# A change to a kernel

A Trainium2 kernel in raw Bass. Each change is traced through the code before it is run; then its result is given, and at the end why.

## The inputs

From the reference program:

~~~python
D_MODEL = 1024
BATCH = 1
SEQ = 512
DEPTH = 2
GLA_HEADS = 4
GLA_DK = 64
GLA_DV = 128
GLA_RANK = 16
GLA_TAU = 16.0
GLA_CHUNK = 64
DIFF_HEADS = 4
DIFF_DH = 64
DIFF_DV = 2 * DIFF_DH
Q_BLOCK = 128
A_QK = GLA_HEADS * GLA_DK
A_V = GLA_HEADS * GLA_DV
B_QK = DIFF_HEADS * 2 * DIFF_DH
B_V = DIFF_HEADS * DIFF_DV
EVEN_IN = 2 * A_QK + 2 * A_V + GLA_RANK + 2 * B_QK + B_V
EVEN_MIX = A_V + B_V
DIL_PATTERNS = ((128, 1), (512, 4), (2048, 16))
DIL_GROUPS = 3
DIL_HEADS = 4
DIL_DH = 128
ODD_IN = DIL_GROUPS * 3 * DIL_HEADS * DIL_DH
ODD_MIX = DIL_HEADS * DIL_DH
D_FF = 2816
CONV_W = 3
EPS = 1e-6
N_EVEN = (DEPTH + 1) // 2
N_ODD = DEPTH // 2
GRID_W = 64
CTX_LEN = 256
HEAD_DIM = 64
ATTN_WIDTH = D_MODEL // 2
N_Q_HEADS = ATTN_WIDTH // HEAD_DIM
N_KV_HEADS = 2
Q_GROUP = N_Q_HEADS // N_KV_HEADS
KV_WIDTH = N_KV_HEADS * HEAD_DIM
ATTN_SCALE = HEAD_DIM ** -0.5
ROPE_THETA = 10000.0
POOL_WINDOWS = (2, 4, 8, 16)
POOL_WIDTH = D_MODEL - ATTN_WIDTH
CHUNK = 128
N_MOD = 9
def setup_inputs(seed=0):
    out = dict(first_inputs(seed))
    for name, value in second_inputs(seed + 1).items():
        if name != "x":
            out[name + "_2"] = value
    return out
def setup_inputs(seed=0):
    import zlib
    import numpy as np
    out = dict(_drawn_inputs(seed))
    spreads = {}
    factors = {'norm_ffn': 2.999,
     'ev_b_a': 2.961,
     'ev_gla_gain': 6.311,
     'ev_dq_gain': 4.566,
     'ev_dk_gain': 4.969,
     'ev_lq1': 6.184,
     'ev_lk1': 8.0,
     'ev_diff_gain': 4.793,
     'od_q_gain': 8.0,
     'od_k_gain': 8.0,
     'ffn_conv_b': 6.192,
     'ctx_2': 8.0,
     'c_ctx_2': 4.253,
     'b_mod_2': 5.589,
     'norm_g_2': 3.245,
     'qk_norm_g_2': 8.0,
     'pool_scale_2': 8.0,
     'v_norm_g_2': 21.575,
     'b_sp_2': 31.081,
     'ev_lq2': 8.0,
     'ev_lk2': 8.0}
    for name, (base, spread) in spreads.items():
        noise = np.random.default_rng([zlib.crc32(name.encode()), seed]).standard_normal(out[name].shape)
        drawn = base * np.exp(spread * noise) if base else spread * noise
        out[name] = __import__('jax').numpy.asarray(drawn.astype(out[name].dtype))
    for name, factor in factors.items():
        out[name] = (out[name] * factor).astype(out[name].dtype)
    return out
~~~

## The kernel

This version passes the check below. Parts that the changes do not touch are left out, as marked.

~~~python
from contextlib import ExitStack
import numpy as np
import concourse.bass as bass
from concourse import mybir
F32 = mybir.dt.float32
F32R = mybir.dt.float32r
U32 = mybir.dt.uint32
ALU = mybir.AluOpType
ACT = mybir.ActivationFunctionType
AX_X = mybir.AxisListType.X
P = 128
D = 1024
DC = D // P
S = 512
TT = S // P
CTX = 256
FF = 2816
FC = FF // P
SLAB = 2048
WPOOL = 512
HW = SLAB // 2
# ... lines 22 to 28 left out
PLAN = {}
# ... lines 30 to 40 left out
HALVED = {"cffn0": ("even_out", 0, "conv0"), "mix1": ("conv0", 30, "odd_in0"), "cffn1": ("odd_out", 0, "conv1"),
# ... lines 42 to 48 left out
HS = S // 2
IN_CLASSES = ("mix1",)
def pool_part(s):
    first, count = PLAN["ctx_ffn"]
    return WPOOL // 2 if first <= s < first + count else WPOOL
def half_cols(norm, row, a):
    if norm not in IN_CLASSES:
# ... lines 56 to 64 left out
SUMS = {n: [(c, 0, S) for c in range(4)] + [(c, a, a + HS) for a in (0, HS) for c in range(4, 8)] if n in HALVED
        else [(c, 0, TOKENS[n]) for c in range(8)] for n in NORM}
UNITS = {n: [(c, a, a + HS) for a in range(0, TOKENS[n], HS) for c in range(8)] for n in NORM}
# ... lines 68 to 76 left out
HALVED_AT = {NORM_ROUND[n]: HALVED[n][:2] for n in HALVED}
# ... lines 78 to 94 left out
PC = {}
# ... lines 96 to 105 left out
KE_GLA, KE_SCAN, NEVEN = 0, 128, 640
# ... lines 107 to 117 left out
def build(nc, w_rank, stream, mod_stream, c_rows, params, xT, ctxT, keep, k_even, k_odd, k_a, w_a2, pool_w, w_spT, b_sp, out):
    def ts(i, n):
        return bass.ts(i, n)
    with ExitStack() as es:
        def sb(name, shape, dt=F32):
            return es.enter_context(nc.sbuf_tensor(name, shape, dt))
        def sem(name):
            return es.enter_context(nc.semaphore(name))
# ... lines 126 to 132 left out
        h_hi = sb("h_hi", [P, DC, S], F32R)
        h_lo = sb("h_lo", [P, DC, S], F32R)
        raw = sb("raw", [P, 2, SLAB])
        whi = sb("whi", [P, 2, SLAB], F32R)
        wlo = sb("wlo", [P, 2, SLAB], F32R)
        stg_r, sq_r = scope([("stg_r", [P, 2, S], F32R), ("sq_r", [P, 2, S], F32R)])
        stg = sb("stg", [P, 2, S])
        sq = sb("sq", [P, 2, S])
        ss = sb("ss", [P, S])
        rstd = sb("rstd", [P, 2, S])
# ... lines 143 to 150 left out
        small = sb("small", [P, 64])
# ... lines 152 to 155 left out
        ones = kp[:, KC_ONES:KC_ONES + P]
# ... lines 157 to 172 left out
        oq, okk, ov, ko, ko_r, oP, oW, oWT, oo = scope([
# ... lines 174 to 184 left out
        pairs = [es.enter_context(nc.psum_tensor(f"banks{i}", [P, 2, 512], F32)) for i in range(4)]
        flat = [p_[:].rearrange("p b n -> p (b n)") for p_ in pairs]
        bank = [pairs[i // 2][:, i % 2, :] for i in range(8)]
        acc = [[bank[0], bank[1]], [bank[2], bank[3]]]
        aux = bank[4:8]
        raw_loaded = [sem("raw_loaded0"), sem("raw_loaded1")]
        whi_done = sem("whi_done")
        whi_half = sem("whi_half")
# ... lines 193 to 197 left out
        hi_done = sem("hi_done")
        lo_done = sem("lo_done")
# ... lines 200 to 214 left out
        act_step = sem("act_step")
# ... lines 216 to 230 left out
            return {k: sem(f"{n}_{k}") for k in ("scores", "negmax", "probs", "weights", "turned", "copied", "mixed",
                                                 "taken")}
        def hn_sems(n):
            return {k: sem(f"{n}_{k}") for k in ("sq", "hi", "lo", "stat", "rstd", "out")}
        sem_diff, sem_odd, sem_a = att_sems("diff"), att_sems("odd"), att_sems("rope")
        hn = hn_sems("hn")
        HN, PARTS = {}, {}
# ... lines 238 to 249 left out
        gla = {k: sem(f"gla_{k}") for k in ("la", "abs", "b", "eb", "kk", "turned", "copied", "kv", "state", "att",
                                            "masked", "out", "taken", "lastdiff")}
# ... lines 252 to 255 left out
        DIFF_U = [(hd, t) for hd in range(4) for t in range(TT)]
        ODD_U = [(hh, r) for hh in range(2) for r in range(4)]
        A_U = [(j + 4 * g, t) for j in range(4) for t in range(TT) for g in range(2)]
        def slab_of(name, i=0):
            return PLAN[name][0] + i
        def x_ready(e, norm, c, first_half=False):
# ... lines 262 to 283 left out
        def projections_taken(e, name):
            n = ("even_in", "odd_in0", "odd_in1", "a_in2").index(name) + 1
            e.wait_ge(evac_act, n)
            e.wait_ge(evac_dve, n)
        block = es.enter_context(nc.Block())
        @block.sync
        def _(sp):
# ... lines 291 to 305 left out
            first = slab_of("conv1", 8)
# ... lines 307 to 315 left out
        def _(pe):
            mm = nc.tensor.matmul
            def slab_split(s):
                pe.wait_ge(whi_done, s + 1)
                pe.wait_ge(wlo_done, s + 1)
                pe.wait_ge(wlo_pool_done, s + 1)
# ... lines 322 to 338 left out
            def stat(norm, k):
                cnt = len(SUMS[norm]) - 1
# ... lines 341 to 377 left out
            def halved(norm, a_hi, a_lo, K, split0, after={}):
                s0 = slab_of(*HALVED[norm][:2])
                for i in range(2):
                    slab_out(s0 + i, (s0 + i) % 2, a_hi, a_lo, K, S, split0=split0 if i == 0 else None,
                             after=after if i == 0 else {})
# ... lines 383 to 454 left out
            def last_round(name, T, after=None):
                s = slab_of(name, 30)
                for i in range(4):
                    slab_out(s + i, (s + i) % 2, mid_hi[:, 0], mid_lo[:, 0], 6, T,
                             split0=SPLIT[name][0] + 16 if i == 0 else None)
                    if after and i == 0:
                        stat(after, 0)
            def last_halved(name, norm):
                halved(norm, mid_hi[:, 0], mid_lo[:, 0], 6, SPLIT[name][0] + 16)
            def head_stats(name, tiles, width, T=S):
                for i in tiles:
                    n = HN[name][0] + i
                    o = aux[n % 2][:, 0:T]
                    if n not in PARTS:
                        pe.wait_ge(hn["sq"], n + 1)
                        mm(o, mean_of[width], sq[:, n % 2, 0:T], start=True, stop=True).then_inc(hn["stat"], 1)
                        continue
                    pe.wait_ge(hn["hi"], PARTS[n] + 1)
# ... lines 473 to 484 stand in the diff
                    for b in range(nblocks(n)):
                        last = nc.tensor.transpose(aux[b // 4][:, (b % 4) * P:(b % 4) * P + P],
                                                   w_ap[:, n % 2, b * P:(b + 1) * P], ident)
                    last.then_inc(sems["turned"], 1)
# ... lines 489 to 495 stand in the diff
                        score(n + 2)
                    turn(n)
                    if n > n0:
                        mixed(n - 1)
                mixed(end - 1)
# ... lines 501 to 507 left out
            mm(aux[2][:, 0:2], ones, small[:, 0:2], start=True, stop=True).then_inc(lam_sem["sum"], 1)
# ... lines 509 to 531 left out
            def gla_att(p):
# ... lines 533 to 535 left out
                else:
                    pe.wait_ge(gla["taken"], 2)
# ... lines 538 to 567 left out
            for i in range(5, 11):
                slab_out(s + i, (s + i) % 2, h_hi, h_lo, DC, S, after=steps[i])
                if i >= 8:
                    head_stats("qk", [2 * i - 16, 2 * i - 15], 64)
            slab_tokens(s + 11, (s + 11) % 2, toks, after={0: lambda: gla_out(1)})
# ... lines 573 to 580 stand in the diff
                for c in range(2):
                    mask(dst[c][:, t * P:(t + 1) * P], causal_r[:])
                for c in range(2):
                    last = onto_mask(dst[c][:, 0:(t + 1) * P], bq[64 * c:64 * c + 64, hd, t * P:(t + 1) * P],
                                     bk[64 * c:64 * c + 64, hd, 0:(t + 1) * P])
                return last
            def diff_mix(n):
                hd, t = DIFF_U[n]
                if t == 0 and hd >= 2:
                    pe.wait_ge(sem_diff["taken"], hd - 1)
                for b in range(t + 1):
# ... lines 592 to 598 stand in the diff
            last_halved("conv0", "mix1")
            for ps in range(2):
                s = slab_of(f"odd_in{ps}")
                for i in range(6):
                    if ps or i >= 2:
                        slab_out(s + i, (s + i) % 2, h_hi, h_lo, DC, S)
                    if i:
                        head_stats(f"odd{ps}", [2 * i - 2, 2 * i - 1], 128)
                for g in range(3):
# ... lines 608 to 614 stand in the diff
                    mask(dst[0], ko_r[:, KO_NEAR + r * S:KO_NEAR + (r + 1) * S])
                    mask(dst[1][:, 0:2 * P], ko_r[:, KO_G1:KO_G1 + 2 * P])
                    onto_mask(dst[0], oq[:, hh, r * P:(r + 1) * P], okk[:, hh, :])
                    for g in (1, 2):
                        last = onto_mask(dst[1][:, (g - 1) * P:g * P], oq[:, 2 * g + hh, r * P:(r + 1) * P],
                                         okk[:, 2 * g + hh, r * P:(r + 1) * P])
                    return last
                def odd_mix(n):
                    hh, r = ODD_U[n % 8]
                    if r == 0 and n // 4 >= 2:
                        pe.wait_ge(stg_ready, SPLIT["odd"][0] + n // 4 - 1)
                    o = aux[2 + hh % 2][:, r * P:(r + 1) * P]
                    for b in range(6):
                        v = ov[:, 0, b, hh * P:(hh + 1) * P] if b < 4 else ov[:, b - 3, r, hh * P:(hh + 1) * P]
# ... lines 629 to 635 stand in the diff
            ffn("ctx_ffn", CTX, split_h=SPLIT["ctx0"][0], middle="m00")
            last_round("ctx_ffn", CTX)
            pe.wait_ge(m00_hi, 16)
            pe.wait_ge(m00_lo, 16)
            ffn("ffn00", S, middle="ctx1")
# ... lines 641 to 659 left out
            def rotate(i):
                pe.wait_ge(hn["out"], HN["a"][0] + i + 1)
                if i >= 2:
                    pe.wait_ge(rope["done"], i - 1)
                src = qa[:, i, :] if i < 4 else kall[:, CTX:]
                mm(aux[2 + i % 2][:], ka[:, KA_ROT:KA_ROT + P], src, start=True, stop=True).then_inc(rope["rot"], 1)
# ... lines 666 to 693 left out
            pe.wait_ge(hn["out"], HN["ctx"][0] + 1)
# ... lines 695 to 704 left out
                            last.then_inc(sem_a["scores"], 1)
# ... lines 706 to 763 left out
            slab_out(s + 7, (s + 7) % 2, h_hi, h_lo, DC, S,
                     after={2: lambda: c_mixes(0, 4), 5: lambda: c_mix(4), 7: lambda: c_mixes(5, 8)})
            halved("m12", h_hi, h_lo, DC, SPLIT["c"][0])
            ffn("ffn11", S, lead=2)
            last_round("ffn11", S)
        @block.scalar
        def _(act):
            step = [0]
            def link(ins):
                step[0] += 1
# ... lines 774 to 785 stand in the diff
                if k == 0:
                    if STAT_AT[norm]:
                        act.wait_ge(stat_done, STAT_AT[norm])
                    dst = ss[:, a:b]
                else:
                    if k >= 3:
                        act.wait_ge(sum_done, SUM_AT[norm] + k - 2)
                    dst = sq[:, k % 2, a:b]
                A(dst, res[TOKENS[norm]][:, c, a:b], ACT.Square).then_inc(sq_ready, 1)
            def split_extra(s):
                act.wait_ge(raw_loaded[s % 2], 16 * (s // 2 + 1))
                A(w_hi(s)[:, 0:HW], raw[:, s % 2, 0:HW], ACT.Copy).then_inc(whi_half, 1)
                A(w_hi(s)[:, HW:], raw[:, s % 2, HW:], ACT.Copy).then_inc(whi_done, 1)
# ... lines 799 to 805 left out
            def inverse(name, k=0):
                a, b = (0, TOKENS[name]) if name not in HALVED else (k * HS, k * HS + HS)
                act.wait_ge(stat_done, STAT_AT[name] + k + 1)
                if hn_count[0]:
                    act.wait_ge(hn["out"], hn_count[0])
                r = rstd[:, RSTD_SLOT[name], a:b]
                inv_rms(aux[0][:, a:b], r, r).then_inc(rstd_ready, 1)
            def unit_hi(norm, u):
# ... lines 814 to 818 left out
                if shift is None:
                    A(dst, y, ACT.Copy).then_inc(hi_done, 1)
                else:
                    A(dst, y, ACT.Identity, bias=shift).then_inc(hi_done, 1)
            def halved(norm, then=None):
                s0 = slab_of(*HALVED[norm][:2])
                for i in range(2):
                    split_next(s0 + i)
                    square(norm, 2 * i)
                    square(norm, 2 * i + 1)
                split_extra(s0 + 4)
# ... lines 830 to 838 stand in the diff
                for u in range(4):
                    unit_hi(norm, u)
                square(norm, 10)
                square(norm, 11)
                for u in range(4, 8):
# ... lines 844 to 850 left out
            def split_hi(n, dst, T=S):
                act.wait_ge(stg_ready, n + 1)
                A(dst, stg[:, n % 2, 0:T], ACT.Copy).then_inc(hi_done, 1)
            def head_square(n, src, T=S):
                if n >= 2:
                    act.wait_ge(hn["stat"], n - 1)
                A(sq[:, n % 2, 0:T], src, ACT.Square).then_inc(hn["sq"], 1)
                if n in PARTS:
                    act.wait_ge(hn["sq"], n + 1)
                    A(sq_hi(n, T), sq[:, n % 2, 0:T], ACT.Copy).then_inc(hn["hi"], 1)
            def head_inverse(n, T=S):
                act.wait_ge(hn["stat"], n + 1)
                if n >= 2:
                    act.wait_ge(hn["out"], n - 1)
                r = rstd[:, n % 2, 0:T]
                inv_rms(aux[n % 2][:, 0:T], r, r).then_inc(hn["rstd"], 1)
            def head_step(name, i, s, srcs):
                n = HN[name][0] + i
                for k in range(n - 2, n):
                    if k >= HN[name][0]:
                        head_inverse(k)
                act.wait_ge(whi_done, s + 3)
                for j, src in enumerate(srcs):
                    if j:
                        act.wait_ge(wlo_done, s + 3)
                    head_square(n + j, src)
                hn_count[0] = n + len(srcs)
# ... lines 878 to 889 stand in the diff
                if isinstance(i2, int):
                    src = mod_stream[m]
                else:
                    src = mod_stream[bass.ds(m + per * i2, 1), :, :].rearrange("a p n -> (a p) n")
                act.dma_start(mraw[:, m % 2], src).then_inc(mod_loaded[m % 2], 16)
            def ffn(name, kind, T, layer, middle=None, early=None, each=None):
                s0, n0 = slab_of(name), SPLIT[name][0]
                def chunk(s, slot, c, i2, n, dst):
# ... lines 898 to 903 left out
                    act.wait_ge(slab_done, s + 1 + i2)
                    if kind == "conv":
                        wc = PC["conv_w"] + layer * 3 * 2 * FC
                        bc = PC["conv_b"] + layer * 2 * FC
                        act.wait_ge(stg_ready, n - 1 + i2)
                        A(cg[:, b, 0:T], g, ACT.Identity, scale=par[:, bass.ds(wc + 2 * 2 * FC + c + i2, 1)],
                          bias=par[:, bass.ds(bc + c + i2, 1)]).then_inc(center_done, 1)
                        A(cv[:, b, 0:T], v, ACT.Identity, scale=par[:, bass.ds(wc + 2 * 2 * FC + FC + c + i2, 1)],
                          bias=par[:, bass.ds(bc + FC + c + i2, 1)]).then_inc(center_done, 1)
                    else:
                        act.wait_ge(stg_ready, n - 1 + i2)
# ... lines 915 to 918 left out
                    if kind == "conv":
                        act.wait_ge(tap_done, 4 * (CONV_CH[name] + c) + 2 + 4 * i2)
                        A(sg[:, b, 0:T], cg[:, b, 0:T], ACT.Silu).then_inc(silu_done, 1)
                    act.wait_ge(stg_ready, n + 1 + i2)
                    A(dst, stg[:, b, 0:T], ACT.Copy).then_inc(hi_done, 1)
# ... lines 924 to 951 left out
            def last_round(s0, norm=None, each=None):
                for i in range(4):
                    split_next(s0 + i)
                    if norm:
                        square(norm, 2 * i)
# ... lines 957 to 971 stand in the diff
                def copy(n):
                    act.wait_ge(sems["turned"], n + 1)
                    if n >= 2:
                        act.wait_ge(sems["mixed"], n - 1)
                    w = width(n)
                    A(wt_ap[:, n % 2, 0:w], flat[2][:, 0:w], ACT.Copy).then_inc(sems["copied"], 1)
                expo(n0)
                for n in range(n0, end):
                    if n + 1 < end:
                        expo(n + 1)
                    copy(n)
                    if after is not None:
                        after(n)
# ... lines 985 to 998 left out
            A(whi[:, 0, 0:NRANK], raw[:, 0, 0:NRANK], ACT.Copy).then_inc(whi_done, 1)
            act.wait_ge(raw_loaded[1], 16)
            A(whi[:, 1, :], raw[:, 1, :], ACT.Copy).then_inc(whi_done, 1)
# ... lines 1002 to 1009 left out
            A(small[:, 2:4], aux[2][:, 0:2], ACT.Exp).then_inc(lam_sem["exp"], 1)
# ... lines 1011 to 1014 left out
            def gla_pair(p):
# ... lines 1016 to 1020 left out
                A(kk[:, p, :], gt[:, 1, :], ACT.Ln, bias=ones[:, 0:1]).then_inc(gla["abs"], 1)
# ... lines 1022 to 1024 left out
                A(gt[:, 1, :], gb[:, p, :], ACT.Exp, scale=-1.0 / 16)
                A(decay[:, p, :], gb[:, p, 63:S:64], ACT.Exp, scale=1.0 / 16)
                act.wait_ge(gla["b"], 2 * p + 2)
                A(gt[:, 3, :], gt[:, 2, :], ACT.Exp, scale=1.0 / 16).then_inc(gla["lastdiff"], 1)
            def tokens_out(dst, i, k):
                s = slab_of("even_in", i)
                act.wait_ge(slab_done, s + 1)
                ins = A(dst[:, 0:2, 256 * k:256 * k + 256], acc[s % 2][0][:].rearrange("p (t n) -> p t n", n=256),
# ... lines 1033 to 1039 stand in the diff
            tokens_out(av, 4, 1)
            for p in range(2):
                act.wait_ge(gla["turned"], p + 1)
                A(kkT[:, p, :], aux[2 + p][:], ACT.Copy).then_inc(gla["copied"], 1)
            for i in range(2):
                s = slab_of("even_in", 5 + i)
# ... lines 1046 to 1052 left out
            for i in range(4):
                qk, j = (bq, bk)[i // 2], 2 * (i % 2)
                take("even_in", 7 + i, qk[:, j, :])
                head_step("qk", 2 * i, slab_of("even_in", 7 + i), [qk[:, j, :], qk[:, j + 1, :]])
            tokens_out(bv, 11, 0)
            head_step("qk", 8, slab_of("even_in", 11), [])
            head_norm("gla", [gt[:, j, :] for j in range(4)], ready=lambda i: act.wait_ge(gla["taken"], i + 1))
            tokens_out(bv, 12, 1)
            projections_taken(act, "even_in")
            def diff_out(hd):
# ... lines 1063 to 1074 stand in the diff
                    act.wait_ge(sem_diff["taken"], i + 1)
                    head_square(HN["diff"][0] + i, bq[:, i, :])
                if i:
                    head_inverse(HN["diff"][0] + i - 1)
                if i >= 2:
                    split_hi(SPLIT["even"][0] + 2 + i, h_hi[:, 2 + i, :])
            hn_count[0] = HN["diff"][0] + 4
            split_hi(SPLIT["even"][0] + 7, h_hi[:, 7, :])
# ... lines 1083 to 1088 left out
            for ps in range(2):
                nm = f"odd_in{ps}"
                if ps:
                    act.wait_ge(sem_odd["mixed"], 8)
# ... lines 1093 to 1096 left out
                for g in range(3):
# ... lines 1098 to 1102 left out
                    split_next(s)
                    if g == 0:
                        head_step(f"odd{ps}", 12, s, [])
                projections_taken(act, nm)
                def odd_hi(j):
                    act.wait_ge(stg_ready, SPLIT["odd"][0] + j + 1)
                    A(h_hi[:, j, :], oo[:, j, :], ACT.Copy).then_inc(hi_done, 1)
# ... lines 1110 to 1116 stand in the diff
                for k in range(8):
                    square("ctx0", k)
                load_ln_exp()
            ffn("conv1", "conv", S, 1, early=ctx_squares)
            split_next(slab_of("conv1", 30))
            inverse("ctx0")
            square("m00", 0)
            square("m00", 1)
# ... lines 1125 to 1153 left out
            for c in range(4):
                A(hc_hi[:, c, :], cx[:, c, :], ACT.Copy).then_inc(hc_hi_done, 1)
            take("a_in", 2, kall[:, CTX:])
            head_step("a", 4, slab_of("a_in", 2), [kall[:, CTX:]])
            for c in range(4, 8):
                A(hc_hi[:, c, :], cx[:, c, :], ACT.Copy).then_inc(hc_hi_done, 1)
# ... lines 1160 to 1168 left out
            def a_exp(n):
# ... lines 1170 to 1173 left out
                A(aP[:, b, :], flat[b][:, 0:768], ACT.Exp, bias=small[:, SM_MAX + b:SM_MAX + b + 1],
                  accum_out=small[:, SM_SUM + 4 * b:SM_SUM + 4 * b + 1]).then_inc(sem_a["probs"], 1)
# ... lines 1176 to 1246 left out
        def _(dve):
            V = nc.vector
            step = [0]
            def link(ins):
                step[0] += 1
                ins.then_inc(dve_step, 1)
                dve.wait_ge(dve_step, step[0])
            def split_next(s, i2=0):
                if s + 2 < NSLAB:
                    dve.wait_ge(whi_half, s + 1 + i2)
                    dve.wait_ge(slab_done, s + 1 + i2)
                    w = slice(pool_part(s), HW)
                    V.tensor_tensor(wlo[:, s % 2, w], raw[:, s % 2, w], whi[:, s % 2, w].bitcast(F32), ALU.subtract)
                    dve.wait_ge(whi_done, s + 3 + i2)
                    V.tensor_tensor(wlo[:, s % 2, HW:], raw[:, s % 2, HW:], whi[:, s % 2, HW:].bitcast(F32),
                                    ALU.subtract).then_inc(wlo_done, 1)
# ... lines 1263 to 1266 left out
            def split_extra(s):
                dve.wait_ge(whi_half, s - 1)
                V.tensor_tensor(w_lo(s)[:, WPOOL:HW], raw[:, s % 2, WPOOL:HW], w_hi(s)[:, WPOOL:HW].bitcast(F32),
                                ALU.subtract)
                dve.wait_ge(whi_done, s + 1)
                V.tensor_tensor(w_lo(s)[:, HW:], raw[:, s % 2, HW:], w_hi(s)[:, HW:].bitcast(F32),
                                ALU.subtract).then_inc(wlo_done, 1)
# ... lines 1274 to 1302 left out
            def units(norm):
                cnt = len(UNITS[norm])
# ... lines 1305 to 1309 left out
            def residual_half(s, r, gate, first_half, order):
# ... lines 1311 to 1315 left out
                for j in range(2):
# ... lines 1317 to 1319 left out
                    ps = acc[s % 2][j][:, 0:HS] if first_half else aux[s - slab_of(*HALVED_AT[r])][:, j * HS:j * HS + HS]
                    y = x[:, c, a:a + HS]
                    if gate is None:
                        ins = V.tensor_tensor(y, ps, y, ALU.add)
                    else:
                        ins = V.scalar_tensor_tensor(out=y, in0=ps, scalar=gates[:, gate, c:c + 1], in1=y, op0=ALU.mult,
                                                     op1=ALU.add)
                    ins.then_inc(x_written, 1)
            def halved(norm, gate):
                r, s0 = NORM_ROUND[norm], slab_of(*HALVED[norm][:2])
                halves = 2 * list(HALVED).index(norm)
# ... lines 1331 to 1362 left out
            def residual(s, r, T, gate):
                i = s[1]
                dve.wait_ge(slab_done, s[0] + i + 1)
                for j in range(2):
# ... lines 1367 to 1369 left out
                    ps, y = acc[(s[0] + i) % 2][j][:, 0:T], res[T]
                    if gate is None:
                        ins = V.tensor_tensor(y[:, c, :], ps, y[:, c, :], ALU.add)
                    else:
                        ins = V.scalar_tensor_tensor(out=y[:, c, :], in0=ps, scalar=gates[:, gate, c:c + 1],
# ... lines 1375 to 1406 left out
            def ffn(name, kind, T, layer, gate, middle=None, early=None, each=None):
                s0, n0 = slab_of(name), SPLIT[name][0]
                def chunk(s, slot, c, i2, n):
                    b = n % 2
                    g, v = acc[slot][0], acc[slot][1]
                    if kind == "conv":
                        wc = PC["conv_w"] + layer * 3 * 2 * FC
                        k0 = CONV_CH[name] + c
                        for h, (buf, ps) in enumerate(((cg, g), (cv, v))):
                            dve.wait_ge(center_done, 2 * k0 + h + 1 + 2 * i2)
                            for tap, sh in ((1, 1), (0, 2)):
                                if sh == 2:
                                    dve.wait_ge(tap_done, 4 * k0 + 2 * h + 1 + 4 * i2)
                                V.scalar_tensor_tensor(
                                    out=buf[:, b, sh:T], in0=ps[:, 0:T - sh],
                                    scalar=par[:, bass.ds(wc + tap * 2 * FC + h * FC + c + i2, 1)],
                                    in1=buf[:, b, sh:T], op0=ALU.mult, op1=ALU.add).then_inc(tap_done, 1)
                        split_next(s, i2)
                        dve.wait_ge(tap_done, 4 * k0 + 4 + 4 * i2)
# ... lines 1426 to 1428 left out
                    dve.wait_ge(silu_done, SILU_CH[name] + c + 1 + i2)
                    dve.wait_ge(hi_done, n - 1 + i2)
                    dve.wait_ge(lo_done, n - 1 + i2)
                    V.tensor_tensor(stg[:, b, 0:T], sg[:, b, 0:T], right, ALU.mult).then_inc(stg_ready, 1)
# ... lines 1433 to 1469 left out
            def square_lo(name, i, T=S):
                n = HN[name][0] + i
                dve.wait_ge(hn["hi"], PARTS[n] + 1)
                V.tensor_tensor(sq_lo(n, T), sq[:, n % 2, 0:T], sq_hi(n, T).bitcast(F32), ALU.subtract)\
                    .then_inc(hn["lo"], 1)
            def head_out(name, i, src, gain, dst, T=S):
                n = HN[name][0] + i
                dve.wait_ge(hn["rstd"], n + 1)
# ... lines 1478 to 1500 stand in the diff
                    b = n % 2
                    dve.wait_ge(sems["probs"], n + 1)
                    if n >= n0 + 2:
                        dve.wait_ge(sems["turned"], n - 1)
                    w = nblocks(n) * P
                    sums = small[:, SM_SUM + 4 * b:SM_SUM + 4 * b + ncomp]
                    if n >= 1:
# ... lines 1508 to 1514 stand in the diff
                            .then_inc(sems["weights"], 1)
                    else:
                        link(V.reciprocal(small[:, 44:45], sums))
                        V.tensor_scalar(w_ap[:, b, 0:w], p_ap[:, b, 0:w], small[:, 44:45], None, ALU.mult)\
                            .then_inc(sems["weights"], 1)
                negmax(n0)
# ... lines 1521 to 1527 stand in the diff
                        after(n - 2)
                after(end - 2)
                after(end - 1)
            def take(name, i, dst, w=S):
                s = slab_of(name, i)
                dve.wait_ge(slab_done, s + 1)
                if dst is not None:
                    ins = V.tensor_copy(dst, acc[s % 2][1][:, 0:w])
# ... lines 1536 to 1555 left out
            dve.wait_ge(whi_done, 1)
            V.tensor_tensor(wlo[:, 0, 0:HR], raw[:, 0, 0:HR], whi[:, 0, 0:HR].bitcast(F32), ALU.subtract)\
                .then_inc(wlo_done, 1)
            dve.wait_ge(whi_done, 2)
# ... lines 1560 to 1565 left out
            def qk_out(i):
                t_ = (bq, bk)[i // 4][:, i % 4, :]
                gain = small[:, 22:23] if i < 4 else par[:, PC["dk_gain"]:PC["dk_gain"] + 1]
                head_out("qk", i, t_, gain, t_)
            ba = PC["b_a"]
            def gla_pair(p):
# ... lines 1572 to 1581 left out
                V.tensor_tensor(gt[:, 2, :].rearrange("p (n c) -> p n c", c=64),
                                g3[:, :, 63:64].to_broadcast([P, 8, 64]), g3, ALU.subtract).then_inc(gla["b"], 1)
                dve.wait_ge(gla["lastdiff"], p + 1)
                V.tensor_tensor(kk[:, p, :], ak[:, p, :], gt[:, 3, :], ALU.mult).then_inc(gla["kk"], 1)
                V.scalar_tensor_tensor(out=aq[:, p, :], in0=aq[:, p, :], scalar=0.125, in1=gt[:, 0, :],
                                       op0=ALU.mult, op1=ALU.mult).then_inc(gla["eb"], 1)
                V.tensor_tensor(ak[:, p, :], ak[:, p, :], gt[:, 1, :], ALU.mult).then_inc(gla["eb"], 1)
# ... lines 1589 to 1597 left out
            def gla_state(n):
# ... lines 1599 to 1601 left out
                for hd in range(4):
# ... lines 1603 to 1606 left out
                    else:
                        ins = V.scalar_tensor_tensor(out=gst[b:b + 64, p, n, :], in0=gst[b:b + 64, p, n - 1, :],
# ... lines 1609 to 1620 left out
            def gla_take(hd):
                dve.wait_ge(gla["out"], hd + 1)
                V.tensor_copy(gt[:, hd, :], aux[2 + hd % 2][:]).then_inc(gla["taken"], 1)
# ... lines 1624 to 1660 left out
            dve.wait_ge(gla["taken"], 4)
            gg = PC["gla_gain"]
            head_norm("gla", [gt[:, j, :] for j in range(4)], par[:, gg:gg + 1])
            tokens_out(bv, 12, 1)
            projections_taken(dve, "even_in")
            n0 = SPLIT["even"][0]
# ... lines 1667 to 1680 stand in the diff
            for ps in range(2):
                nm = f"odd_in{ps}"
                if ps:
                    dve.wait_ge(sem_odd["mixed"], 8)
                def odd_out(i):
                    qk, j = (oq, okk)[i % 2], 2 * (i // 2)
                    gain = (small[:, 21:22], par[:, PC["odk"]:PC["odk"] + 1])[i % 2]
# ... lines 1688 to 1709 left out
                def odd_lo(j):
                    dve.wait_ge(hi_done, SPLIT["odd"][0] + j + 1)
                    V.tensor_tensor(h_lo[:, j, :], oo[:, j, :], h_hi[:, j, :].bitcast(F32), ALU.subtract)\
                        .then_inc(lo_done, 1)
                def odd_after(n):
                    hh, r = ODD_U[n % 8]
                    if r == 3:
                        dve.wait_ge(sem_odd["mixed"], n + 1)
# ... lines 1718 to 1721 left out
                attention(sem_odd, 8 * ps, 8 * ps + 8, 1, oP, oW, lambda n: 6, odd_after,
# ... lines 1723 to 1820 left out
                dve.wait_ge(sem_a["scores"], n + 1)
# ... lines 1822 to 1865 left out
            def c_gate(g):
                dve.wait_ge(cmix["mixed"], g + 1)
                src = aux[g % 4][:].rearrange("p (t n) -> p t n", n=P)
# ... lines 1869 to 1893 left out
        def _(pool):
            G = nc.gpsimd
            step = [0]
            def link(ins):
                step[0] += 1
                ins.then_inc(pool_step, 1)
                pool.wait_ge(pool_step, step[0])
            def split_w(slot, half_at, done_at, wd):
                pool.wait_ge(whi_half, half_at)
# ... lines 1903 to 1905 left out
            def split_extra(s):
                pool.wait_ge(whi_half, s - 1)
                G.tensor_tensor(w_lo(s)[:, 0:WPOOL], raw[:, s % 2, 0:WPOOL], w_hi(s)[:, 0:WPOOL].bitcast(F32),
                                ALU.subtract).then_inc(wlo_pool_done, 1)
            def splits(s0, n):
                if s0 + n - 1 + 2 in EXTRA:
                    n -= 2
                    assert s0 + n + 2 in EXTRA
                    splits(s0, n)
                    for s in range(s0 + n + 2, s0 + n + 4):
                        split_extra(s)
                    return
                loop = max(0, min(n, NSLAB - 2 - s0)) // 2
                if loop > 1:
                    with pool.Fori(0, loop) as i:
                        for j in range(2):
                            split_w((s0 + j) % 2, s0 + j + 1 + 2 * i, s0 + j + 1 + 2 * i, pool_part(s0))
                else:
                    loop = 0
                for s in range(s0 + 2 * loop, s0 + n):
                    if s + 2 < NSLAB:
                        split_w(s % 2, s + 1, s + 1, pool_part(s))
            def split_h(name, T=S, first=0, count=8):
                for c in range(first, first + count):
                    n = SPLIT[name][0] + c
                    pool.wait_ge(hi_done, n + 1)
                    G.tensor_tensor(h_lo[:, c, 0:T], stg[:, n % 2, 0:T], h_hi[:, c, 0:T].bitcast(F32), ALU.subtract)\
                        .then_inc(lo_done, 1)
            def ffn(name, T):
                s0, n0 = slab_of(name), SPLIT[name][0]
                def up(s, c0, cnt, slot_mid):
                    with pool.Fori(0, cnt // 2) as i:
                        for j in range(2):
                            split_w((s + j) % 2, s + j + 1 + 2 * i, s + j + 1 + 2 * i, pool_part(s0))
                            pool.wait_ge(hi_done, n0 + c0 + j + 1 + 2 * i)
                            G.tensor_tensor(mid_lo[:, slot_mid, bass.ds(2 * i + j, 1), 0:T],
                                            stg[:, (n0 + c0 + j) % 2, 0:T].unsqueeze(1),
                                            mid_hi[:, slot_mid, bass.ds(2 * i + j, 1), 0:T].bitcast(F32),
                                            ALU.subtract).then_inc(lo_done, 1)
                up(s0, 0, 8, 0)
                up(s0 + 8, 8, 8, 1)
                splits(s0 + 16, 4)
                up(s0 + 20, 16, 6, 0)
                splits(s0 + 26, 4)
                splits(s0 + 30, 4)
            pool.wait_ge(whi_done, 1)
            G.tensor_tensor(wlo[:, 0, HR:NRANK], raw[:, 0, HR:NRANK], whi[:, 0, HR:NRANK].bitcast(F32), ALU.subtract)\
                .then_inc(wlo_pool_done, 1)
# ... lines 1954 to 1960 stand in the diff
                if j == 0:
                    pool.wait_ge(hn["out"], HN["gla"][0] + 4)
                if j >= 2:
                    pool.wait_ge(hi_done, n0 + j - 1)
                    pool.wait_ge(lo_done, n0 + j - 1)
                G.tensor_tensor(stg[:, (n0 + j) % 2, :], gt[:, j, :], sag[:, j, :], ALU.mult).then_inc(stg_ready, 1)
# ... lines 1967 to 1973 stand in the diff
            splits(slab_of("odd_out"), 4)
            ffn("conv1", S)
            ffn("ctx_ffn", CTX)
            ffn("ffn00", S)
            splits(slab_of("a_in"), 6)
            projections_taken(pool, "a_in2")
            pool.wait_ge(stage_loaded, 80)
            W = 16 + S
            for g, win in enumerate(POOL_WINDOWS):
                src, k, bufs = pp[:, g, :], 1, [pa, pb]
                while k < win:
# ... lines 1985 to 1987 left out
                    src, k, bufs = dst, 2 * k, bufs[::-1]
# ... lines 1989 to 1991 left out
                G.tensor_tensor(pd[:, g, :], pd[:, g, :], pp[:, g, 8:8 + S], ALU.subtract).then_inc(poolm["diff"], 1)
# ... lines 1993 to 2026 left out
    for ps in range(2):
# ... lines 2028 to 2075 left out
def constants():
# ... lines 2077 to 2085 left out
    even = np.zeros((P, NEVEN), np.float32)
# ... lines 2087 to 2107 left out
    for g, w in enumerate(POOL_WINDOWS):
        count = np.clip(t + w // 2, 0, S) - np.clip(t - w // 2, 0, S)
        a[:, KA_CNT + g * S:KA_CNT + (g + 1) * S] = 1.0 / count
    return keep, even, odd, a
def kernel(**inputs):
# ... lines 2113 to 2115 left out
    keep, even, odd, rotary = constants()
# ... lines 2117 to 2138 left out
~~~

## The check

Each version is built for the chip and then run in the instruction-level simulator with its race detector on. The run must end, and the outputs must be finite and agree with the reference within bounds. A version can fail by a data race, a semaphore race, a deadlock, NaN or inf, wrong values, a read of memory that it has not written, or a refusal by the build. The simulator fills memory that was never written with NaN and refuses most reads of bytes that still belong to an earlier tile. The race detector takes semaphore waits and drains, with what follows from them, as order. Queue order serves between TensorE's matmuls and transposes, except in the row-tile case below; on another engine it does not order a compute instruction's write after an earlier compute instruction's read, whatever the distance. It also counts as data races, when nothing orders them, two engines on one PSUM bank and 32-partition quadrant, reads included; two matmuls from different row tiles of one tiling mode into one bank and quadrant; and two Pool instructions in which different Q7 cores both read or both write the same 16 partitions, the cores being counted from each operand's start partition. A wait on an engine's compute instruction covers its earlier compute instructions. Most reads of SBUF or PSUM bytes last written under another tensor's name are refused, padding included.

## Change 1, to the kernel above

~~~diff
--- before.py
+++ after.py
@@ -473,12 +473,14 @@
                     pe.wait_ge(hn["lo"], PARTS[n] + 1)
                     mm(o, mean_r[width][:], sq_hi(n, T), start=True, stop=False)
                     mm(o, mean_r[width][:], sq_lo(n, T), start=False, stop=True).then_inc(hn["stat"], 1)
-            def attention(sems, n0, end, scores, nblocks, w_ap, mix):
+            def attention(sems, n0, end, scores, nblocks, w_ap, mix, name, last_slab):
                 def score(n):
                     if n >= n0 + 2:
                         pe.wait_ge(sems["probs"], n - 1)
-                    scores(n, acc[n % 2]).then_inc(sems["scores"], 1)
+                    scores(n, acc[(n + last_slab + 1) % 2]).then_inc(sems["scores"], 1)
                 def turn(n):
+                    if n == 0 and name == "even_in":
+                        pe.wait_ge(hn["rstd"], HN["gla"][0] + 4)
                     pe.wait_ge(sems["weights"], n + 1)
                     if n >= 1:
                         pe.wait_ge(sems["copied"], n)
@@ -489,7 +491,9 @@
                 def mixed(n):
                     pe.wait_ge(sems["copied"], n + 1)
                     mix(n).then_inc(sems["mixed"], 1)
+                slab_split(last_slab + 1)
                 score(n0)
+                projections_taken(pe, name)
                 score(n0 + 1)
                 for n in range(n0, end):
                     if n + 2 < end:
@@ -573,8 +577,6 @@
             head_stats("qk", [6, 7], 64)
             slab_tokens(s + 12, (s + 12) % 2, toks, after={1: lambda: head_stats("gla", [0, 1], 128),
                                                            2: lambda: head_stats("gla", [2, 3], 128)})
-            projections_taken(pe, "even_in")
-            pe.wait_ge(hn["rstd"], HN["gla"][0] + 4)
             pe.wait_ge(hn["out"], HN["qk"][0] + 8)
             def diff_scores(n, dst):
                 hd, t = DIFF_U[n]
@@ -592,7 +594,8 @@
                     last = mm(aux[2 + hd % 2][:, t * P:(t + 1) * P], bv[:, b, hd * P:(hd + 1) * P],
                               dtmp[2][:, n % 2, b * P:(b + 1) * P], start=(b == 0), stop=(b == t))
                 return last
-            attention(sem_diff, 0, 16, diff_scores, lambda n: DIFF_U[n][1] + 1, dtmp[1], diff_mix)
+            attention(sem_diff, 0, 16, diff_scores, lambda n: DIFF_U[n][1] + 1, dtmp[1], diff_mix,
+                      "even_in", slab_of("even_in", 12))
             halved("cffn0", h_hi, h_lo, DC, SPLIT["even"][0],
                    after={i: (lambda i=i: head_stats("diff", [i], 128)) for i in range(4)})
             ffn("conv0", S, lead=2)
@@ -608,7 +611,6 @@
                     slab_tokens(s + 6 + g, (s + 6 + g) % 2, toks)
                     if g == 0:
                         head_stats(f"odd{ps}", [10, 11], 128)
-                projections_taken(pe, f"odd_in{ps}")
                 pe.wait_ge(hn["out"], HN[f"odd{ps}"][0] + 12)
                 def odd_scores(n, dst):
                     hh, r = ODD_U[n % 8]
@@ -629,7 +631,8 @@
                         last = mm(o, v, oWT[:, n % 2, b * P:(b + 1) * P], start=(b == 0), stop=(b == 5))
                     return last
                 pe.wait_ge(masks_ready, 5)
-                attention(sem_odd, 8 * ps, 8 * ps + 8, odd_scores, lambda n: 6, oW, odd_mix)
+                attention(sem_odd, 8 * ps, 8 * ps + 8, odd_scores, lambda n: 6, oW, odd_mix,
+                          f"odd_in{ps}", slab_of(f"odd_in{ps}", 8))
             halved("cffn1", h_hi, h_lo, 4, SPLIT["odd"][0])
             ffn("conv1", S, lead=2)
             last_round("conv1", S, after="ctx0")
@@ -774,12 +777,14 @@
                 ins.then_inc(act_step, 1)
                 act.wait_ge(act_step, step[0])
             A = nc.scalar.activation
-            def split_next(s, i2=0):
+            def split_next(s, i2=0, halves=(0, 1)):
                 if s + 2 < NSLAB:
                     act.wait_ge(raw_loaded[s % 2], 16 * ((s + 2) // 2 + 1) + 8 * i2)
                     act.wait_ge(slab_done, s + 1 + i2)
-                    A(whi[:, s % 2, 0:HW], raw[:, s % 2, 0:HW], ACT.Copy).then_inc(whi_half, 1)
-                    A(whi[:, s % 2, HW:], raw[:, s % 2, HW:], ACT.Copy).then_inc(whi_done, 1)
+                    if 0 in halves:
+                        A(whi[:, s % 2, 0:HW], raw[:, s % 2, 0:HW], ACT.Copy).then_inc(whi_half, 1)
+                    if 1 in halves:
+                        A(whi[:, s % 2, HW:], raw[:, s % 2, HW:], ACT.Copy).then_inc(whi_done, 1)
             def square(norm, k):
                 c, a, b = SUMS[norm][k]
                 x_ready(act, norm, c, first_half=(a == 0 and b == HS and norm in HALVED))
@@ -830,9 +835,14 @@
                 load_ln_exp()
                 square(norm, 4)
                 square(norm, 5)
-                split_extra(s0 + 5)
-                square(norm, 6)
-                square(norm, 7)
+                if norm == "cffn1":
+                    square(norm, 6)
+                    square(norm, 7)
+                    split_extra(s0 + 5)
+                else:
+                    split_extra(s0 + 5)
+                    square(norm, 6)
+                    square(norm, 7)
                 inverse(norm, 0)
                 square(norm, 8)
                 square(norm, 9)
@@ -878,12 +888,12 @@
             def head_norm(name, srcs, ready):
                 n0 = HN[name][0]
                 cnt = len(srcs)
-                for i in range(cnt + 1):
+                for i in range(cnt + 2):
                     if i < cnt:
                         ready(i)
                         head_square(n0 + i, srcs[i])
-                    if i:
-                        head_inverse(n0 + i - 1)
+                    if i >= 2:
+                        head_inverse(n0 + i - 2)
                 hn_count[0] = n0 + cnt
             def mod_load(m, used, i2, per):
                 act.wait_ge(mod_col, used + 2 * i2)
@@ -957,15 +967,16 @@
                         square(norm, 2 * i + 1)
                     if each:
                         each(8 + i)
-            def attention(sems, n0, end, width, ncomp, p_ap, wt_ap, after=None):
+            def attention(sems, n0, end, width, ncomp, p_ap, wt_ap, last_slab, after=None):
                 def expo(n):
                     act.wait_ge(sems["negmax"], n + 1)
                     if n >= n0 + 2:
                         act.wait_ge(sems["weights"], n - 1)
                     b = n % 2
+                    scores = flat[(n + last_slab + 1) % 2]
                     for c in range(ncomp):
                         w = width(n)
-                        last = A(p_ap[:, b, c * S:c * S + w], flat[b][:, c * S:c * S + w], ACT.Exp,
+                        last = A(p_ap[:, b, c * S:c * S + w], scores[:, c * S:c * S + w], ACT.Exp,
                                  bias=small[:, SM_MAX + 2 * b + c:SM_MAX + 2 * b + c + 1],
                                  accum_out=small[:, SM_SUM + 4 * b + c:SM_SUM + 4 * b + c + 1])
                     last.then_inc(sems["probs"], 1)
@@ -1033,7 +1044,8 @@
                         ACT.Copy)
                 if i == 12:
                     ins.then_inc(evac_act, 1)
-                split_next(s)
+                else:
+                    split_next(s)
             gla_pair(0)
             tokens_out(av, 3, 0)
             gla_pair(1)
@@ -1063,12 +1075,14 @@
                 act.wait_ge(sem_diff["mixed"], 4 * hd + 4)
                 A(bq[:, hd, :], aux[2 + hd % 2][:], ACT.Copy).then_inc(sem_diff["taken"], 1)
             def diff_after(n):
+                if n >= 14:
+                    split_next(slab_of("even_in", 12), halves=(n - 14,))
                 if n % 4 == 0 and n:
                     diff_out(n // 4 - 1)
                 if n % 3 == 0 and 3 <= n <= 12:
                     j = n // 3 - 1
                     split_hi(SPLIT["even"][0] + j, h_hi[:, j, :])
-            attention(sem_diff, 0, 16, lambda n: (DIFF_U[n][1] + 1) * P, 2, dtmp[0], dtmp[2], diff_after)
+            attention(sem_diff, 0, 16, lambda n: (DIFF_U[n][1] + 1) * P, 2, dtmp[0], dtmp[2], slab_of("even_in", 12), diff_after)
             diff_out(3)
             for i in range(5):
                 if i < 4:
@@ -1110,7 +1124,7 @@
                 def odd_units(n):
                     if n in (8, 9, 13):
                         odd_hi({8: 0, 9: 1, 13: 2}[n])
-                attention(sem_odd, 8 * ps, 8 * ps + 8, lambda n: 768, 1, oP, oWT, odd_units)
+                attention(sem_odd, 8 * ps, 8 * ps + 8, lambda n: 768, 1, oP, oWT, slab_of(nm, 8), odd_units)
             odd_hi(3)
             halved("cffn1", ACT.Silu)
             def ctx_squares():
@@ -1478,23 +1492,20 @@
                 V.scalar_tensor_tensor(out=dst, in0=src, scalar=gain, in1=rstd[:, n % 2, 0:T], op0=ALU.mult,
                                        op1=ALU.mult).then_inc(hn["out"], 1)
             def head_norm(name, srcs, gain):
-                for i, src in enumerate(srcs):
-                    if HN[name][0] + i in PARTS:
+                cnt = len(srcs)
+                for i in range(cnt + 2):
+                    if i < cnt:
                         square_lo(name, i)
-                        if i == 0:
-                            continue
-                        head_out(name, i - 1, srcs[i - 1], gain, srcs[i - 1])
-                        if i == len(srcs) - 1:
-                            head_out(name, i, src, gain, src)
-                    else:
-                        head_out(name, i, src, gain, src)
+                    if i >= 2:
+                        head_out(name, i - 2, srcs[i - 2], gain, srcs[i - 2])
             def attention(sems, n0, end, ncomp, p_ap, w_ap, nblocks, after, last_slab):
                 def negmax(n):
                     b = n % 2
                     dve.wait_ge(sems["scores"], n + 1)
                     if n >= n0 + 2:
                         dve.wait_ge(sems["probs"], n - 1)
-                    src = pairs[b][:, :, 0:nblocks(n) * P] if ncomp == 2 else flat[b][:, 0:768]
+                    k = (n + last_slab + 1) % 2
+                    src = pairs[k][:, :, 0:nblocks(n) * P] if ncomp == 2 else flat[k][:, 0:768]
                     V.tensor_reduce(small[:, SM_MAX + 2 * b:SM_MAX + 2 * b + ncomp], src, AX_X, ALU.max, negate=True)\
                         .then_inc(sems["negmax"], 1)
                 def weights(n):
@@ -1508,7 +1519,8 @@
                         dve.wait_ge(sems["weights"], n)
                     if ncomp == 2:
                         link(V.reciprocal(small[:, 44:46], sums))
-                        link(V.tensor_tensor(small[:, 46:47], small[:, 45:46], small[:, 5:6], ALU.mult))
+                        link(V.scalar_tensor_tensor(out=small[:, 46:47], in0=small[:, 45:46], scalar=small[:, 5:6],
+                                                    in1=ones[:, 0:1], op0=ALU.mult, op1=ALU.mult))
                         link(V.tensor_scalar(w_ap[:, b, 0:w], p_ap[:, b, 0:w], small[:, 44:45], None, ALU.mult))
                         V.scalar_tensor_tensor(out=w_ap[:, b, 0:w], in0=p_ap[:, b, S:S + w], scalar=small[:, 46:47],
                                                in1=w_ap[:, b, 0:w], op0=ALU.mult, op1=ALU.add)\
@@ -1521,7 +1533,7 @@
                 for n in range(n0, end):
                     if n + 1 < end:
                         negmax(n + 1)
-                    if n == n0:
+                    if n == n0 and ncomp == 1:
                         split_next(last_slab)
                     weights(n)
                     if n >= n0 + 2:
@@ -1667,14 +1679,22 @@
             dve.wait_ge(hn["out"], HN["gla"][0] + 4)
             attention(sem_diff, 0, 16, 2, dtmp[0], dtmp[1], lambda n: DIFF_U[n][1] + 1, lambda n: None,
                       slab_of("even_in", 12))
-            dve.wait_ge(sem_diff["taken"], 4)
+            split_next(slab_of("even_in", 12))
             def free(i):
                 stg_free(n0 + 4 + i)
+            def diff_lo(j):
+                dve.wait_ge(hi_done, n0 + 5 + j)
+                V.tensor_tensor(h_lo[:, 4 + j, :], stg[:, (n0 + j) % 2, :], h_hi[:, 4 + j, :].bitcast(F32),
+                                ALU.subtract).then_inc(lo_done, 1)
             for j in range(4):
+                dve.wait_ge(sem_diff["taken"], j + 1)
                 head_out("diff", j, bq[:, j, :], small[:, 6:7], bq[:, j, :])
                 free(j)
                 dve.wait_ge(hn["out"], HN["diff"][0] + j + 1)
                 V.tensor_copy(stg[:, (n0 + 4 + j) % 2, :], bq[:, j, :]).then_inc(stg_ready, 1)
+                if j:
+                    diff_lo(j - 1)
+            diff_lo(3)
             halved("cffn0", None)
             ffn("conv0", "conv", S, 0, None)
             halved("mix1", None)
@@ -1954,7 +1974,7 @@
             pool.wait_ge(whi_done, 2)
             G.tensor_tensor(wlo[:, 1, 0:WPOOL], raw[:, 1, 0:WPOOL], whi[:, 1, 0:WPOOL].bitcast(F32), ALU.subtract)\
                 .then_inc(wlo_pool_done, 1)
-            splits(slab_of("even_in"), 13)
+            splits(slab_of("even_in"), 12)
             projections_taken(pool, "even_in")
             n0 = SPLIT["even"][0]
             for j in range(4):
@@ -1967,7 +1987,7 @@
                 if j:
                     split_h("even", first=j - 1, count=1)
             split_h("even", first=3, count=1)
-            split_h("even", first=4, count=4)
+            splits(slab_of("even_in", 12), 1)
             splits(slab_of("even_out"), 4)
             ffn("conv0", S)
             splits(slab_of("odd_in0"), 18)
~~~

### Trace

1. Hunks in order.
- PE `attention`: scores go to `acc[(n + last_slab + 1) % 2]`; `turn(0)` waits `hn["rstd"]` (even only); `slab_split(last_slab + 1)` stands before `score(n0)`, `projections_taken` after it. The old waits before both attentions are removed.
- ACT `split_next` gains `halves`; `halved("cffn1")` moves `split_extra(s0 + 5)` behind squares 6 and 7.
- ACT `head_norm`: the inverse lags by two; `expo` reads `flat[(n + last_slab + 1) % 2]`.
- ACT `tokens_out` i=12 drops `split_next`; `diff_after` does it in halves at n=14, 15.
- DVE `head_norm`: `head_out` lags by two; `negmax` uses index k; `small[:, 46:47]` comes from `scalar_tensor_tensor` with `ones`; `split_next(last_slab)` only for ncomp 1, otherwise after the attention.
- DVE `diff_lo` writes `h_lo[:, 4..7]`, increments `lo_done`; `taken` wait is per j.
- Pool: `splits(even_in, 12)`, one more split later; `split_h(first=4)` removed.

2. Score banks. With L the last slab, `score(n0)` writes `acc[(n0 + L + 1) % 2]`; n0 is 0 or 8, so this is the slot of slab L-1. All three engines use the same k. Are L-1's readers finished? `slab_split(L+1)` waits `whi_done >= L+2` and `wlo_done >= L+2`. The count s+1 means slab s is split, and slab L+1 is split by `split_next(L-1)`. In `tokens_out(bv, 11, 0)` and the odd g loop the copy precedes `split_next(s)` on ACT, so the wait covers it. The DVE counterpart is left out. `score(n0+1)` writes L's slot behind `projections_taken`. From n0+2 on, `probs >= n-1` frees the slot, and `expo` waits on `negmax`, so DVE's read is covered.

3. Can `slab_split(L+1)` be met? Even case: Pool `splits(s0, 12)` issues `split_w` for s0..s0+11. The two initial increments plus one per s give `wlo_pool_done = s+3` after s, so s0+11 = L-1 gives L+2. It precedes `projections_taken(pool)`. ACT and DVE reach L-1 before the attention. Met. Odd case: `splits(odd_in0, 18)` covers both passes.

4. Inputs of `score(n0)` without the evacuation wait: `bq`, `bk`, `oq`, `okk` are covered by the kept `hn["out"]` waits, the masks by `masks_ready`. `bv` and `ov` are read in `mix`, after `projections_taken`. For ps=1 `turn(8)` waits `copied >= 8` as before. For even `turn(0)`, the transposes into `aux[0]` wait `rstd >= gla0+4`, which ACT reaches in `head_norm("gla")` before its attention, without needing `turn`. The removed `rstd` wait thus protects only aux, and `score` touches banks 0-3.

5. Gla norm, n = g..g+3. ACT: sq g, sq g+1, sq g+2, inv g, sq g+3, inv g+1, inv g+2, inv g+3. PE: stat g, g+1 (after token 1), g+2, g+3 (after token 2). Stat g+2 overwrites `aux[g % 2]`, which `head_inverse(g)` reads, and PE's printed waits are only `hn["sq"]`, or `hn["hi"]` and `hn["lo"]`. Old order: sq g, sq g+1, inv g, sq g+2, so `sq`/`hi` of g+2 came after inv g and covered it. New order: `head_square(g+2)` is issued before `head_inverse(g)`. Compare `head_step`: it runs `head_inverse(k)` for k in n-2, n-1 before the squares, which is the order that closes this. Does `lo` close it? DVE new loop: i=2 runs `square_lo(2)` and then `head_out(0)`. `square_lo(2)` waits only `hn["hi"] >= PARTS+1`. The old DVE order was lo 0, lo 1, out 0, lo 2, where `head_out(0)` waited `rstd >= g+1`. Now `lo` g+2 precedes that wait. So neither path orders inv g before stat g+2.

6. Other PE waits between the two `head_stats("gla")` calls lie in `slab_tokens`, which is left out. Any such wait concerns slab L. ACT's increments after inv g on semaphores that PE waits on are `hn["sq"]`/`hn["hi"]` of g+3, `rstd`, then `evac_act`; PE waits for g+3's only after issuing stat g+2. `square_lo` is now called unconditionally and indexes `PARTS[n]`, so gla tiles use the hi/lo path or the build raises a key error; the old code's branch suits either. On the hi/lo path: `mm(o, mean_r[width][:], sq_hi(n, T), start=True...)` writes `aux[g % 2]` once DVE has finished lo g+2, while ACT runs `inv_rms(aux[n % 2][:, 0:T], r, r)` straight after the hi copy of g+2. A TensorE write and a ScalarE read fall on one bank with no semaphore between them. The Trainium skill, page "PSUM — Partial Sum Buffer", states that such a pair collides and must be guarded by bank and quadrant. The same holds for g+3: ACT issues sq g+3 before inv g+1, DVE issues lo g+3 after out g, which implies only `rstd >= g+1`, i.e. inv g. Stat g+3 writes `aux[(g+1) % 2]` against inv g+1 (`rstd` count g+2). A second unordered pair.

7. Does the new order deadlock instead? sq g+2 waits `stat >= g+1`, given by stat g. inv g waits `out >= g-1`, from the qk tiles, whose `head_out` DVE placement is left out and unchanged. inv g+2 waits `out >= g+1`: DVE out g needs lo g+2 first, which needs hi g+2, already issued. No cycle, so the run reaches the race. If ACT's read loses in time, the rstd of head 0 would come from head 2's statistic; the detector reports the missing order either way.

8. Deferred split of L+2. ACT half 0 at n=14, half 1 at n=15, both waiting `slab_done >= L+1`. DVE `split_next(L)` follows its attention and waits `whi_half >= L+1`, `whi_done >= L+3`. Pool's `splits(L, 1)` waits `whi_half`. PE first needs L+2 as the second slab of `halved("cffn0")`, after the diff stats in slab L+1; ACT's halves come earlier. Counts keep their order.

9. `diff_lo(j)` reads `stg[:, (n0 + j) % 2]`, same parity as n0+4+j, after `hi_done >= n0+5+j`, which ACT's `split_hi` gives only after `stg_ready`, covering DVE's copy. In this round `lo_done` now has two incrementers: Pool gives n0+1..n0+4, DVE the rest. `diff_lo(0)` follows `free(1)`; `stg_free` is left out, so whether it orders Pool's fourth increment is not shown. This lies after step 6 in any case.

10. The new `scalar_tensor_tensor` has all operands in SBUF from partition 0, `ones` is already used as an operand, and `link` orders it after the reciprocal. The cffn1 reordering changes ACT order only; its `x_ready` lines are left out.

11. Weighing: steps 2-4, 8 and 10 close on printed waits. Steps 5-6 show stat g+2 and g+3 writing `aux[0]`/`aux[1]` with nothing ordering them after `head_inverse(g)` and `(g+1)`; the missing order exists on every schedule and is met during slab 12 of `even_in`, before the attention and before the possible `lo_done` issue of step 9. The forecast is a data race on those PSUM banks.

Verdict before the run: it fails with a data race (chance of passing: 10 in 100).

### Result

The version failed with a data race.

~~~text
PsumBankConflict: PSUM bank conflict (core 0): PE WRITE(banks2) and the earlier Activation READ(banks2) both use PSUM bank 4, partitions 0-31, and nothing orders them: the earlier instruction is Activation instruction #128 and engine PE is only synchronized with Activation instructions through #127.
Prior Instruction I-14952 : ACT Activation wait:S[hn_out]>=7 out=[dt.float32@rstd_set:[[1024, 128], [1, 512]]] in=[dt.float32@banks2_set:[[1024, 128], [1, 512]], dt.float32@par_set:[[603, 128], [1, 1]], 1, 0] func=ActivationFunctionType.Ln  update:S[act_step]++1
Current Instruction I-1210 :  PE Matmult wait:S[hn_lo]>=11 out=[dt.float32@banks2_set:[[1024, 128], [1, 512]]] in=[dt.float32r@stg_r_set:[[1024, 128], [1, 512]], dt.float32r@mean_r128_set:[[128, 128], [1, 128]]] start_tensor_calc=True stop_tensor_calc=False tile_size=(128, 128) tile_position=(0, 0) 
~~~

## Trying a fix

Steps 5 and 6 found this. The waits `hn_out>=7` and `hn_lo>=11` mark `head_inverse(8)` reading `aux[0]` and statistic 10 overwriting it. Statistic 11 has the same gap after `head_inverse(9)`. PE must wait for `rstd` count n-1; that keeps the two-tile lag.

~~~diff
--- before.py
+++ after.py
@@ -472,4 +472,6 @@
                     pe.wait_ge(hn["hi"], PARTS[n] + 1)
                     pe.wait_ge(hn["lo"], PARTS[n] + 1)
+                    if n >= 2:
+                        pe.wait_ge(hn["rstd"], n - 1)
                     mm(o, mean_r[width][:], sq_hi(n, T), start=True, stop=False)
                     mm(o, mean_r[width][:], sq_lo(n, T), start=False, stop=True).then_inc(hn["stat"], 1)
~~~

The `rstd` increment of `head_inverse(n - 2)` follows its read of the bank, so statistic n now comes after it, for 10 and 11 alike. No cycle appears: `head_inverse(8)` needs only statistic 8 and earlier outputs, and `head_inverse(9)` likewise. Printed `head_step` already inverts before squaring. The remaining risk is a fault that this one hid, such as the two incrementers of `lo_done`, where `stg_free` likely supplies the order, or left-out readers of the score banks. Chance of passing: 77 in 100.

The patched version passed the check.

The run confirms that the wait removes the reported conflict and that the guarded version ends cleanly; it was not run on a chip. Pair 9 and 11 was not tested alone. "PE must wait" is too strong: DVE's `head_out` before `square_lo` would also order statistic g+2. Tile number 10 assumes `PARTS[n]` equals n, in left-out lines. The two inverses also stand on ACT behind squares 10 and 11, whose waits need nothing from statistics 10 and 11, so there is still no cycle. The patch cures the fault: the overlap that it takes away, between that statistic and the inverse, is the conflict itself, and the lagged loops stay.

## Why change 1 failed

The rule, from the Trainium skill, "PSUM — Partial Sum Buffer": two engines on one bank and quadrant need a semaphore between them. Before the change, `head_inverse(g)` came before square g+2 on ACT, so PE's wait on `hn["hi"]` covered it. A chip could be harmed, depending on timing (not run): an overlap raises a collision error, and a late read takes head 0's rstd from head 2's statistic.

The trace in hindsight. Steps 5 and 6 decided it, with the right pair. The `hn_lo` wait in the message settles step 6's doubt: the gla tiles take the hi/lo path. The second pair of step 6 is closed by the same wait in the patched version. Step 9's doubt about two incrementers of `lo_done` rests on the left-out `stg_free`; the simulator run of the patched version raised nothing on it. Steps 2, 6, 7 and 10 rested partly on left-out lines (DVE `tokens_out`, `slab_tokens`, the placement of the qk `head_out`, `x_ready`) and said so. Step 2's copy in the odd `g` loop and step 3's increment in `split_w` also stand in left-out lines, which those steps did not say. Step 11 was therefore too strong in saying that steps 2, 3 and 10 close on printed waits.

To carry over. When a consumer's lag is deepened in a pipeline that shares two PSUM slots, check every producer write into slot n % 2 for a wait that still follows the read of tile n-2, since that order may have come only from the issue order of the old loop.
